# A change to a kernel

A Trainium2 kernel in Tile. Each change is traced through the code before it is run; then its result is given, and at the end why.

## The inputs

From the reference program:

~~~python
D_MODEL = 1024
BATCH = 1
SEQ = 1024
DEPTH = 1
GRID_W = 64
CTX_LEN = 256
N_MIXERS = 4
EPS = 1e-6
N_MOD = 6
FNET_GROUPS = 4
FNET_GROUP_DIM = D_MODEL // FNET_GROUPS
NA_HEADS = 16
NA_HEAD_DIM = D_MODEL // NA_HEADS
NA_WIN_ROWS = 8
NA_WIN_COLS = 16
SG_CHUNK = 128
SG_GROUPS = 4
SG_DIM = D_MODEL
SG_GROUP_DIM = SG_DIM // SG_GROUPS
ATT_HEADS = 16
ATT_KV_HEADS = 4
ATT_GROUP = ATT_HEADS // ATT_KV_HEADS
ATT_HEAD_DIM = D_MODEL // ATT_HEADS
ATT_Q_BLOCK = 128
ROPE_THETA = 10000.0
FFN_DIM = 2816
FFN_CONV = 3
kernel_name = "hybrid_interleaved_diffusion_trunk"
_drawn_inputs = setup_inputs
def setup_inputs(seed: int = 0) -> dict:
    key = jax.random.key(seed)
    ks = iter(jax.random.split(key, 32))
    D = D_MODEL
    inv = D ** -0.5
    n_a, n_b, n_c, n_d = (_layers_using(m) for m in range(N_MIXERS))
    qkv_dim = (ATT_HEADS + 2 * ATT_KV_HEADS) * ATT_HEAD_DIM
    return {
        "x": _normal(next(ks), (BATCH, SEQ, D), 1.0),
        "c": _normal(next(ks), (BATCH, D), 1.0),
        "ctx": _normal(next(ks), (BATCH, CTX_LEN, D), 1.0),
        "c_ctx": _normal(next(ks), (D,), 1.0),
        "w_mod": _normal(next(ks), (DEPTH, D, N_MOD * D), 0.5 * inv),
        "b_mod": _normal(next(ks), (DEPTH, N_MOD * D), 0.01),
        "g_norm_mix": 1.0 + _normal(next(ks), (DEPTH, D), 0.02),
        "g_norm_ffn": 1.0 + _normal(next(ks), (DEPTH, D), 0.02),
        "w_ffn_up": _normal(next(ks), (DEPTH, D, 2 * FFN_DIM), inv),
        "w_ffn_conv": _normal(next(ks), (DEPTH, FFN_CONV, FFN_DIM), FFN_CONV ** -0.5),
        "b_ffn_conv": _normal(next(ks), (DEPTH, FFN_DIM), 0.01),
        "w_ffn_down": _normal(next(ks), (DEPTH, FFN_DIM, D), FFN_DIM ** -0.5),
        "w_fnet_out": _normal(next(ks), (n_a, D, D), inv),
        "w_na_qkv": _normal(next(ks), (n_b, D, 3 * D), inv),
        "na_rel_bias": _normal(next(ks), (n_b, NA_HEADS, 2 * NA_WIN_ROWS - 1, 2 * NA_WIN_COLS - 1), 0.1),
        "w_na_out": _normal(next(ks), (n_b, D, D), inv),
        "w_sg_in": _normal(next(ks), (n_c, D, 2 * SG_DIM), inv),
        "g_sg_v": 1.0 + _normal(next(ks), (n_c, SG_DIM), 0.02),
        "w_sg_spatial": _normal(next(ks), (n_c, SG_GROUPS, SG_CHUNK, SG_CHUNK), SG_CHUNK ** -0.5),
        "b_sg_spatial": 1.0 + _normal(next(ks), (n_c, SG_GROUPS, SG_CHUNK), 0.01),
        "w_sg_out": _normal(next(ks), (n_c, SG_DIM, D), SG_DIM ** -0.5),
        "w_att_qkv": _normal(next(ks), (n_d, D, qkv_dim), inv),
        "g_att_q": 1.0 + _normal(next(ks), (n_d, ATT_HEAD_DIM), 0.02),
        "g_att_k": 1.0 + _normal(next(ks), (n_d, ATT_HEAD_DIM), 0.02),
        "w_att_out": _normal(next(ks), (n_d, ATT_HEADS * ATT_HEAD_DIM, D), (ATT_HEADS * ATT_HEAD_DIM) ** -0.5),
        "g_final": 1.0 + _normal(next(ks), (D,), 0.02),
    }
def setup_inputs(seed=0):
    import zlib
    import numpy as np
    out = dict(_drawn_inputs(seed))
    spreads = {}
    factors = {'b_mod': 5.031, 'g_norm_mix': 8.0, 'g_norm_ffn': 8.0, 'b_ffn_conv': 47.9, 'g_final': 8.168}
    for name, (base, spread) in spreads.items():
        noise = np.random.default_rng([zlib.crc32(name.encode()), seed]).standard_normal(out[name].shape)
        drawn = base * np.exp(spread * noise) if base else spread * noise
        out[name] = jnp.asarray(drawn.astype(out[name].dtype))
    for name, factor in factors.items():
        out[name] = (out[name] * factor).astype(out[name].dtype)
    return out
~~~

## The kernel

This version passes the check below.

~~~python
from contextlib import ExitStack
import numpy as np
import concourse.bass as bass
import concourse.tile as tile
from concourse import mybir
from concourse._compat import with_exitstack
F32 = mybir.dt.float32
F32R = mybir.dt.float32r
AF = mybir.ActivationFunctionType
ALU = mybir.AluOpType
PSUM = bass.MemoryType.PSUM
D = 1024
L = 1024
KT = 8
NCH = 22
EPS = 1e-6
V_BMOD, V_GMIX, V_GFFN, V_GFIN, V_W0, V_W1, V_W2, V_BC, V_C, V_SEL = 0, 48, 56, 64, 72, 94, 116, 138, 160, 168
NV = 171
K_CS, K_SL, K_ID = 0, 512, 544
NK = 672
@with_exitstack
def fourier_ffn_kernel(ctx: ExitStack, tc: tile.TileContext, xf, xs, xt, cb, wmod, vecs, cst, ml, sp, wfa, wfb, wfl, wup,
                       wdn, out):
    nc = tc.nc
    P = 128
    const = ctx.enter_context(tc.tile_pool(name="const", bufs=1, reuse_waits="tile"))
    psum = ctx.enter_context(tc.tile_pool(name="psum", bufs=1, reuse_waits="tile", space=PSUM))
    def bank(name):
        return psum.tile([P, 512], F32, tag="b", bufs=6, name=name)
    def small(name):
        return psum.tile([P, 512], F32, tag="m", bufs=2, name=name)
    vec = const.tile([P, NV], F32, name="vec")
    mods = const.tile([P, 6, KT], F32, name="mods")
    G1 = const.tile([P, KT], F32, name="G1")
    G2 = const.tile([P, KT], F32, name="G2")
    ngt1 = const.tile([P, KT], F32, name="ngt1")
    ones = const.tile([P, P], F32, name="ones")
    nc.vector.memset(ones, 1.0)
    mhalf = const.tile([P, 16], F32, name="mhalf")
    nc.vector.memset(mhalf, -0.5)
    ident = const.tile([P, P], F32, name="ident")
    wu0 = ctx.enter_context(tc.tile_pool(name="wu0", bufs=1, reuse_waits="tile"))
    wm = ctx.enter_context(tc.tile_pool(name="wm", bufs=1, reuse_waits="tile", side="right"))
    pq_pool = tc.tile_pool(name="pq", bufs=1, reuse_waits="tile", side="right")
    pq = pq_pool.__enter__()
    xp_pool = tc.tile_pool(name="xp", bufs=1, reuse_waits="tile", side="right")
    xp = xp_pool.__enter__()
    ck_pool = tc.tile_pool(name="ck", bufs=1, reuse_waits="tile")
    ck = ck_pool.__enter__().tile([P, K_ID], F32, name="ck")
    st_pool = tc.tile_pool(name="stage", bufs=1, reuse_waits="tile")
    st = st_pool.__enter__()
    xst = st.tile([36, D], F32, name="xst")
    spt = st.tile([36, D], F32, name="spt")
    junk0 = st.tile([P, D], F32, name="junk0")
    xraw = [None] * 8
    for k in (1, 3, 5, 7, 0, 2, 4, 6):
        xraw[k] = st.tile([P, D], F32, name=f"xr{k // 4}{k % 4}")
    nc.sync.dma_start(out=xst, in_=xs)
    crow = st.tile([1, D], F32, name="crow")
    nc.sync.dma_start(out=crow, in_=cb)
    cps = [small(f"c{x}") for x in range(2)]
    for x in range(2):
        nc.tensor.matmul(cps[x], lhsT=ones[0:1, :], rhs=crow[:, 512 * x:512 * x + 512], start=True, stop=True)
    for k in range(8):
        nc.sync.dma_start(out=xraw[k], in_=xf[k])
    nc.sync.dma_start(out=spt, in_=sp)
    mls = [xp.tile([P, 512], F32, name=f"mls{i}") for i in range(3)]
    for i in range(3):
        nc.sync.dma_start(out=mls[i], in_=ml[i])
    nc.sync.dma_start(out=vec, in_=vecs)
    nc.sync.dma_start(out=ident, in_=cst[:, K_ID:K_ID + P])
    silc = const.tile([P, D], F32, name="silc")
    sil32 = xp.tile([P, KT, 32], F32, name="sil32")
    nc.gpsimd.memset(sil32, 0.0)
    def stage(name):
        return wm.tile([P, D], F32, tag="wm", bufs=3, name=name)
    loads = [0]
    def wm_load(s, n, late=False):
        if late or loads[0] % 7 < 3:
            t = stage(f"wm{s}{n}")
        else:
            t = wu0.tile([P, D], F32, tag="wu", bufs=4, name=f"wm{s}{n}")
        loads[0] += 1
        nc.sync.dma_start(out=t, in_=wmod[s, n])
        return t
    def mod_bias(s, src):
        nc.vector.tensor_tensor(out=mods[:, s, :], in0=src, in1=vec[:, V_BMOD + 8 * s:V_BMOD + 8 * s + 8], op=ALU.add)
    def mod_tiles(s, lo, hi, late=False):
        for n in range(lo, hi):
            t = wm_load(s, n, late)
            nc.vector.tensor_tensor_reduce(out=t, in0=t, in1=silc, scale=1.0, scalar=0.0, op0=ALU.mult, op1=ALU.add,
                                           accum_out=mods[:, s, n:n + 1])
    def mod_section(s, late=False):
        mod_tiles(s, 0, KT, late)
        mod_bias(s, mods[:, s, :])
    def mod_section_pe(s):
        rows = [small(f"gr{s}{x}") for x in range(2)]
        for q in range(2):
            tiles = []
            for j in range(4):
                if (q, j) == (1, 3):
                    nc.sync.dma_start(out=ck, in_=cst[:, :K_ID])
                tiles.append(wm_load(s, 4 * q + j))
            for x in range(2):
                for j in range(4):
                    nc.tensor.matmul(rows[x][32 * j:32 * j + 32, :], lhsT=sil32[:, 4 * q + j, :],
                                     rhs=tiles[j][:, 512 * x:512 * x + 512], start=(q == 0), stop=(q == 1))
        row = xp.tile([P, D], F32, name=f"row{s}")
        for x in range(2):
            nc.scalar.copy(out=row[:, 512 * x:512 * x + 512], in_=rows[x])
        ps = small(f"gps{s}")
        for n in range(KT):
            nc.tensor.matmul(ps[:, n:n + 1], lhsT=row[:, n * P:(n + 1) * P], rhs=vec[:, V_SEL:V_SEL + 1],
                             start=True, stop=True)
        return ps
    ss = const.tile([P, 9], F32, name="ss")
    rr = const.tile([P, 9], F32, name="rr")
    def rstd_cols(lo, hi, power):
        nc.vector.tensor_scalar(out=rr[:, lo:hi], in0=ss[:, lo:hi], scalar1=1.0 / D, scalar2=EPS,
                                op0=ALU.mult, op1=ALU.add)
        nc.gpsimd.tensor_tensor(out=rr[:, lo:hi], in0=rr[:, lo:hi], in1=power, op=ALU.pow)
    se, de, so, do = (xp.tile([P, D], F32, name=n) for n in ("se", "de", "so", "do"))
    oe, oo = ([xp.tile([P, D], F32, name=f"{n}{i}") for i in range(2)] for n in ("oe", "oo"))
    nc.vector.memset(ss, 1.0)
    def square_sum(i, f):
        src, acc = xraw[4 * i + f], ss[:, 4 * i + f:4 * i + f + 1]
        if f in ((1, 3), (0, 1))[i]:
            junk = st.tile([P, D], F32, tag="z2", bufs=1, name=f"junk{i}{f}")
            nc.vector.tensor_tensor_reduce(out=junk, in0=src, in1=src, scale=1.0, scalar=0.0, op0=ALU.mult,
                                           op1=ALU.add, accum_out=acc)
        else:
            nc.scalar.activation(out=junk0, in_=src, func=AF.Square, accum_out=acc)
    xsr = xp.tile([36, D], F32R, name="xsr")
    spr = xp.tile([36, D], F32R, name="spr")
    halves = (slice(0, 512), slice(512, D))
    ws = {}
    def scaled(i, cs_):
        for f in (0, 2):
            x = xraw[4 * i + f]
            nc.scalar.activation(out=x[:, cs_], in_=x[:, cs_], func=AF.Copy, scale=rr[:, 4 * i + f:4 * i + f + 1])
    def pairs(i, cs_, name, op):
        for n, f in ((name, 0), (name + "2", 2)):
            t = ws[i, n] = st.tile([P, D], F32, tag=n, bufs=1 + (name == "w"), name=f"{n}{i}{cs_.start}")[:, cs_]
            nc.vector.scalar_tensor_tensor(out=t, in0=xraw[4 * i + f + 1][:, cs_],
                                           scalar=rr[:, 4 * i + f + 1:4 * i + f + 2], in1=xraw[4 * i + f][:, cs_],
                                           op0=ALU.mult, op1=op)
    def fold(eng, out, x, y, cs_, op):
        eng.tensor_tensor(out=out[:, cs_], in0=x, in1=y, op=op)
    def odd(i, cs_):
        w, w2 = ws[i, "w"], ws[i, "w2"]
        fold(nc.gpsimd, oe[i], w2, w, cs_, ALU.subtract)
        fold(nc.gpsimd, oo[i], w, w2, cs_, ALU.add)
    def even(i, cs_):
        z, z2 = ws[i, "z"], ws[i, "z2"]
        fold(nc.vector, xraw[4 * i], z, z2, cs_, ALU.add)
        fold(nc.vector, xraw[4 * i + 2], z, z2, cs_, ALU.subtract)
    def both(eng, cs_, f, s_, d_):
        x, y = xraw[f][:, cs_], xraw[4 + f][:, cs_]
        fold(eng, s_, x, y, cs_, ALU.add)
        fold(eng, d_, x, y, cs_, ALU.subtract)
    manual = ExitStack()
    manual.enter_context(tc.manual_schedule(engines={nc.vector.engine}))
    with tc.manual_schedule(engines={nc.gpsimd.engine, nc.scalar.engine}):
        nc.scalar.activation(out=junk0[:36], in_=xst, func=AF.Square, accum_out=ss[:36, 8:9])
        rstd_cols(8, 9, mhalf[:, :1])
        nc.scalar.activation(out=xsr, in_=xst, func=AF.Copy, scale=rr[:36, 8:9])
        nc.vector.scalar_tensor_tensor(out=xsr[32:36], in0=xst[32:36], scalar=rr[32:36, 8:9],
                                       in1=xsr[32:36].bitcast(F32), op0=ALU.mult, op1=ALU.subtract)
        for f in range(4):
            square_sum(0, f)
        rstd_cols(0, 4, mhalf[:, :4])
        full = slice(0, D)
        scaled(0, full)
        for f in range(4):
            square_sum(1, f)
        nc.scalar.copy(out=spr, in_=spt)
        nc.scalar.activation(out=sil32[:, :, 0], in_=vec[:, V_C:V_C + KT], func=AF.Silu)
        pairs(0, full, "w", ALU.subtract)
        fold(nc.gpsimd, oe[0], ws[0, "w2"], ws[0, "w"], full, ALU.subtract)
        rstd_cols(4, 8, mhalf[:, :4])
        fold(nc.gpsimd, oo[0], ws[0, "w"], ws[0, "w2"], full, ALU.add)
        pairs(0, full, "z", ALU.add)
        even(0, full)
        for x, cs_ in enumerate(halves):
            scaled(1, cs_)
            pairs(1, cs_, "w", ALU.subtract)
            odd(1, cs_)
            pairs(1, cs_, "z", ALU.add)
            even(1, cs_)
            both(nc.vector, cs_, 0, se, de)
            both(nc.vector if x else nc.gpsimd, cs_, 2, so, do)
        for x in range(2):
            nc.scalar.activation(out=silc[:, 512 * x:512 * x + 512], in_=cps[x], func=AF.Silu)
    st_pool.__exit__(None, None, None)
    gps1 = mod_section_pe(1)
    ac_pool = tc.tile_pool(name="ac", bufs=1, reuse_waits="tile")
    acp = ac_pool.__enter__()
    ac = [acp.tile([P, 1026], F32, name=f"ac{dt}") for dt in range(KT)]
    dgl = acp.tile([P, KT, 32], F32, name="dgl")
    pst = {}
    def step1_odd(dt, i):
        ds_ = slice(dt * P, (dt + 1) * P)
        if i == 0:
            pst[dt] = bank(f"po{dt}")
            nc.tensor.matmul(pst[dt], lhsT=xsr[:, ds_], rhs=spr[:, 512:], start=True, stop=False)
        for t, c0 in ((oe[i], 0), (oo[i], 256)):
            nc.tensor.matmul(pst[dt][:, c0:c0 + 256], lhsT=t[:, ds_], rhs=mls[i][:, c0:c0 + 256], start=False,
                             stop=(i == 1 and c0 > 0))
        if i == 1:
            nc.scalar.copy(out=ac[dt][:, 2:].rearrange("p (a b) -> p a b", b=512)[:, :, 256:],
                           in_=pst[dt].rearrange("p (a b) -> p a b", b=256))
    def step1_even(dt):
        ds_ = slice(dt * P, (dt + 1) * P)
        ps = bank(f"pe{dt}")
        nc.tensor.matmul(ps, lhsT=xsr[:, ds_], rhs=spr[:, :512], start=True, stop=False)
        for t, o, n, c0 in ((se, 0, 129, 0), (de, 1, 128, 129), (so, 257, 128, 257), (do, 258, 127, 385)):
            nc.tensor.matmul(ps[:, o:o + 2 * n - 1:2], lhsT=t[:, ds_], rhs=mls[2][:, c0:c0 + n], start=False,
                             stop=(t is do))
        nc.gpsimd.memset(ac[dt][:, 257:258], 0.0)
        nc.gpsimd.memset(ac[dt][:, 514:515], 0.0)
        nc.scalar.copy(out=ac[dt][:, 0:257], in_=ps[:, :257])
        nc.scalar.copy(out=ac[dt][:, 515:770], in_=ps[:, 257:])
    for dt in range(3):
        step1_odd(dt, 0)
    for dt in range(KT):
        step1_odd(dt, 1)
        step1_even(dt)
        if dt + 3 < KT:
            step1_odd(dt + 3, 0)
    mod_tiles(0, 0, 5)
    mod_bias(1, gps1[:, :KT])
    nc.vector.scalar_tensor_tensor(out=G1, in0=mods[:, 1, :], scalar=1.0, in1=vec[:, V_GMIX:V_GMIX + 8],
                                   op0=ALU.add, op1=ALU.mult)
    nc.vector.tensor_tensor(out=dgl, in0=ck[:, K_SL:K_SL + 32].unsqueeze(1).broadcast_to([P, KT, 32]),
                            in1=G1.unsqueeze(2).broadcast_to([P, KT, 32]), op=ALU.mult)
    dg = [acp.tile([P, 256], F32, name=f"dg{dt}") for dt in range(KT)]
    for dt in range(KT):
        i = dt % 2
        nc.scalar.activation(out=dg[dt], in_=ck[:, K_CS + 256 * i:K_CS + 256 * i + 256], func=AF.Copy,
                             scale=G1[:, dt:dt + 1])
    mod_tiles(0, 5, 8)
    mod_bias(0, mods[:, 0, :])
    sh1k = const.tile([P, KT], F32, name="sh1k")
    nc.vector.tensor_scalar(out=sh1k, in0=mods[:, 0, :], scalar1=float(L), scalar2=None, op0=ALU.mult)
    xp_pool.__exit__(None, None, None)
    wr_pool = tc.tile_pool(name="wr", bufs=1, reuse_waits="tile", side="right")
    wr = wr_pool.__enter__()
    wx_pool = tc.tile_pool(name="wx", bufs=1, reuse_waits="tile", side="right")
    wx = wx_pool.__enter__()
    W = [[wr.tile([P, 2, D], F32R, name=f"w{g}{x}") for x in "hl"] for g in range(4)]
    wl = wr.tile([P, D], F32R, name="wl")
    units = {}
    def w_prep(k):
        if k >= 16:
            return
        q, g = divmod(k, 4)
        qs = slice(q * 256, q * 256 + 256)
        u = units[k] = wx.tile([P, 3, 256], F32, tag="u", bufs=8, name=f"u{q}{g}")
        nc.sync.dma_start(out=u[:, 0], in_=wfa[g][:, qs])
        nc.sync.dma_start(out=u[:, 2], in_=wfb[g][:, qs])
        nc.gpsimd.tensor_tensor(out=u[:, 1], in0=u[:, 0], in1=u[:, 2], op=ALU.add)
        nc.gpsimd.tensor_tensor(out=u[:, 0], in0=u[:, 0], in1=u[:, 2], op=ALU.subtract)
        nc.scalar.copy(out=W[g][0][:, :, qs], in_=u[:, 0:2])
    def w_lo(*ks, eng=nc.vector):
        for k in ks:
            q, g = divmod(k, 4)
            qs = slice(q * 256, q * 256 + 256)
            hi, lo = W[g]
            eng.tensor_tensor(out=lo[:, :, qs], in0=units[k][:, 0:2], in1=hi[:, :, qs].bitcast(F32),
                                    op=ALU.subtract)
            w_prep(k + 8)
    def w_last(q):
        qs = slice(q * 256, q * 256 + 256)
        wlt = wx.tile([P, 256], F32, tag="wlt", name=f"wlt{q}")
        wlh = wx.tile([P, 256], F32R, tag="wlh", name=f"wlh{q}")
        nc.sync.dma_start(out=wlt, in_=wfl[:, qs])
        nc.scalar.copy(out=wlh, in_=wlt)
        nc.vector.scalar_tensor_tensor(out=wl[:, qs], in0=wlh.bitcast(F32), scalar=vec[:, V_SEL + 1:V_SEL + 2],
                                       in1=wlt, op0=ALU.mult, op1=ALU.add)
    mod_tiles(2, 0, 3)
    for k in range(8):
        w_prep(k)
    ph = [pq.tile([P, 514], F32R, name=f"ph{g}") for g in range(4)]
    pl = [pq.tile([P, 514], F32R, name=f"pl{g}") for g in range(4)]
    qh = [pq.tile([P, 512], F32R, name=f"qh{g}") for g in range(4)]
    ql = [pq.tile([P, 512], F32R, name=f"ql{g}") for g in range(4)]
    p1 = pq.tile([P, 514], F32R, name="p1")
    def split(ps, n, hi, lo, c0):
        nc.scalar.copy(out=hi[:, c0:c0 + n], in_=ps[:, :n])
        nc.vector.tensor_tensor(out=lo[:, c0:c0 + n], in0=ps[:, :n], in1=hi[:, c0:c0 + n].bitcast(F32),
                                op=ALU.subtract)
    l0, l1 = bank("s2l0"), bank("s2l1")
    for i in range(2):
        for ps, n, c0 in ((l0, 258, 0), (l1, 256, 258)):
            for g in range(4):
                dt = 2 * g + i
                nc.tensor.matmul(ps[32 * g:32 * g + 32, :n], lhsT=dgl[:, dt, :], rhs=ac[dt][:, c0:c0 + n],
                                 start=(i == 0), stop=(i == 1 and ps is l1))
    for i in range(2):
        for g in range(4):
            nc.tensor.matmul(l0[32 * g:32 * g + 32, 0:1], lhsT=ck[:, K_SL:K_SL + 32],
                             rhs=sh1k[:, 2 * g + i:2 * g + i + 1], start=False, stop=(i == 1))
    w_lo(0, 1, 2, 3)
    w_last(0)
    mod_tiles(2, 3, 4)
    for ps, n, c0 in ((l0, 258, 0), (l1, 256, 258)):
        p1h = acp.tile([P, 258], F32R, tag="p1h", bufs=1, name=f"p1h{c0}")
        nc.scalar.copy(out=p1h[:, :n], in_=ps[:, :n])
        nc.vector.scalar_tensor_tensor(out=p1[:, c0:c0 + n], in0=p1h[:, :n].bitcast(F32),
                                       scalar=vec[:, V_SEL + 2:V_SEL + 3], in1=ps[:, :n], op0=ALU.mult, op1=ALU.add)
    def gate1():
        mod_tiles(2, 6, 8)
        mod_bias(2, mods[:, 2, :])
        nc.vector.tensor_scalar(out=ngt1, in0=mods[:, 2, :], scalar1=-1.0, scalar2=None, op0=ALU.mult)
    between = [lambda: (w_lo(4, 5, 6, 7, eng=nc.gpsimd), mod_tiles(2, 4, 5)), lambda: mod_tiles(2, 5, 6), gate1,
               lambda: (w_last(1), w_lo(8, 9, 10, 11, eng=nc.gpsimd), mod_tiles(4, 0, 2))]
    for g in range(4):
        p0, p1_, pq_ = bank(f"s2p0_{g}"), bank(f"s2p1_{g}"), bank(f"s2q_{g}")
        for ps, n, c0, k0 in ((p0, 258, 0, 0), (p1_, 256, 258, 0), (pq_, 512, 514, 128)):
            for i in range(2):
                dt = 2 * g + i
                nc.tensor.matmul(ps[:, :n], lhsT=dg[dt][:, k0:k0 + P], rhs=ac[dt][:, c0:c0 + n],
                                 start=(i == 0), stop=(i == 1 and ps is not p0))
            if ps is p0:
                for i in range(2):
                    nc.tensor.matmul(p0[:, 0:1], lhsT=ck[:, K_CS + 256 * i:K_CS + 256 * i + P],
                                     rhs=sh1k[:, 2 * g + i:2 * g + i + 1], start=False, stop=(i == 1))
        split(p0, 258, ph[g], pl[g], 0)
        split(p1_, 256, ph[g], pl[g], 258)
        split(pq_, 512, qh[g], ql[g], 0)
        between[g]()
    ac_pool.__exit__(None, None, None)
    ck_pool.__exit__(None, None, None)
    hp = ctx.enter_context(tc.tile_pool(name="hp", bufs=1, reuse_waits="tile"))
    ha = hp.tile([P, KT, L], F32, name="ha")
    h = [ha[:, dt] for dt in range(KT)]
    tmp = ctx.enter_context(tc.tile_pool(name="tmp", bufs=1, reuse_waits="tile"))
    a2h, a2l = [[None] * 8, [None] * 8], [[None] * 8, [None] * 8]
    def square(acc, src, dt, n, new):
        sq = new() if dt else acc
        nc.scalar.activation(out=sq[:, :n], in_=src, func=AF.Square)
        return sq
    def add_to(acc, sq, n, eng):
        if sq is not acc:
            eng.tensor_tensor(out=acc[:, :n], in0=acc[:, :n], in1=sq[:, :n], op=ALU.add)
    t2 = lambda: tmp.tile([P, 512], F32, tag="t2", bufs=2, name="sq")
    def rstd_col(acc, n):
        q = n // P
        ps = small("ssps")
        for j in range(q):
            nc.tensor.matmul(ps[:, j:j + 1], lhsT=acc[:, j * P:(j + 1) * P], rhs=ones[:, 0:1], start=True, stop=True)
        r = tmp.tile([P, 4], F32, tag="r", bufs=2, name="r")
        nc.vector.tensor_scalar(out=r[:, :q], in0=ps[:, :q], scalar1=1.0 / D, scalar2=EPS, op0=ALU.mult, op1=ALU.add)
        with tc.high_priority():
            nc.gpsimd.tensor_tensor(out=r[:, :q], in0=r[:, :q], in1=mhalf[:, :q], op=ALU.pow)
        return r
    def rstd_diag(r, n, diag):
        for j in range(n // P):
            nc.vector.tensor_scalar(out=diag[:, j * P:(j + 1) * P], in0=ident, scalar1=r[:, j:j + 1], scalar2=None,
                                    op0=ALU.mult)
    def rstd_row(n, diag):
        rb = small("rb")
        nc.tensor.matmul(rb[:, :n], lhsT=ones, rhs=diag[:, :n], start=True, stop=True)
        return rb
    def rstd_bcast(acc, n, diag):
        rstd_diag(rstd_col(acc, n), n, diag)
        return rstd_row(n, diag)
    sacc, ssq = {}, {}
    def fnet_block(blk, then):
        n = 258 if blk == 0 else 256
        pc, qc = (0, 0) if blk == 0 else (258, 256)
        o = 512 * blk
        nl = 257 if blk == 0 else 256
        acc = sacc[blk] = tmp.tile([P, 512], F32, tag="sacc", bufs=1, name=f"sacc{blk}")
        for dt in range(KT):
            ds_ = slice(dt * P, (dt + 1) * P)
            pw, qw = bank(f"pw{blk}{dt}"), bank(f"qw{blk}{dt}")
            k = 0
            for ps, s, ah, al, m, c0 in ((pw, 1, ph, pl, n, pc), (qw, 0, qh, ql, 256, qc)):
                for g in range(4):
                    wh, wlo = W[g][0][:, s], W[g][1][:, s]
                    for x, (lh, rh) in enumerate(((wh, ah[g]), (wh, al[g]), (wlo, ah[g]))):
                        nc.tensor.matmul(ps[:, :m], lhsT=lh[:, ds_], rhs=rh[:, c0:c0 + m],
                                         start=(g == 0 and x == 0), stop=(s == 0 and g == 3 and x == 2))
                if s == 1:
                    nc.tensor.matmul(ps[:, :m], lhsT=wl[:, ds_], rhs=p1[:, c0:c0 + m], start=False, stop=True)
            gp, gn = mods[:, 2, dt:dt + 1], ngt1[:, dt:dt + 1]
            hd = h[dt]
            def upd(dst, src, sc):
                nc.vector.scalar_tensor_tensor(out=dst, in0=src, scalar=sc, in1=dst, op0=ALU.mult, op1=ALU.add)
            first = 1 - blk
            cnt = 256 - first
            rev = lambda t: (t[:, 255:0:-1] if first else t[:, 255::-1])[:, :cnt]
            nc.scalar.activation(out=hd[:, o:o + nl], in_=pw[:, :nl], func=AF.Copy, scale=gp)
            nc.scalar.activation(out=hd[:, o + nl:o + 512], in_=rev(pw), func=AF.Copy, scale=gp)
            upd(hd[:, o:o + 256], qw[:, :256], gn)
            upd(hd[:, o + nl:o + 512], rev(qw), gp)
            nc.gpsimd.dma_start(out=hd[:, o:o + 512], in_=xt[dt][:, o:o + 512], accum_op=ALU.add)
            ssq[blk, dt] = square(acc, hd[:, o:o + 512], dt, 512, t2)
            then(dt)
    def stat(blk, dt):
        add_to(sacc[blk], ssq[blk, dt], 512, nc.gpsimd)
    def norm2(blk, rb, ts, dts=range(KT)):
        o = 512 * blk
        def low(dt):
            nc.vector.scalar_tensor_tensor(out=a2l[blk][dt], in0=ts(dt), scalar=mods[:, 3, dt:dt + 1],
                                           in1=a2h[blk][dt].bitcast(F32), op0=ALU.add, op1=ALU.subtract)
        for dt in dts:
            t = ts(dt)
            nc.vector.scalar_tensor_tensor(out=t, in0=h[dt][:, o:o + 512], scalar=G2[:, dt:dt + 1], in1=rb,
                                           op0=ALU.mult, op1=ALU.mult)
            nc.scalar.activation(out=a2h[blk][dt], in_=t, func=AF.Identity, bias=mods[:, 3, dt:dt + 1])
            if dt:
                low(dt - 1)
        if dts and dt == KT - 1:
            low(dt)
    manual.enter_context(tc.manual_schedule(engines={nc.gpsimd.engine}))
    def while_even(dt):
        if dt > 1:
            stat(0, dt - 2)
        if dt < 4:
            if dt:
                w_lo(*((12,), (13, 14), (15,))[dt - 1])
            mod_tiles(4, 2 + dt, 3 + dt)
        elif dt < 6:
            mod_tiles(4, 2 + dt, 3 + dt)
            mod_tiles(3, dt - 4, dt - 3)
        else:
            mod_tiles(3, dt - 4, dt - 3)
        if dt in (1, 3):
            w_last(2 + dt // 2)
        if dt == 5:
            mod_bias(4, mods[:, 4, :])
            nc.vector.scalar_tensor_tensor(out=G2, in0=mods[:, 4, :], scalar=1.0, in1=vec[:, V_GFFN:V_GFFN + 8],
                                           op0=ALU.add, op1=ALU.mult)
    fnet_block(0, while_even)
    wx_pool.__exit__(None, None, None)
    a2_pool = ctx.enter_context(tc.tile_pool(name="a2e", bufs=1, reuse_waits="tile"))
    for dt in range(KT):
        a2h[0][dt] = a2_pool.tile([P, 512], F32R, name=f"a2h0_{dt}")
        a2l[0][dt] = a2_pool.tile([P, 512], F32R, name=f"a2l0_{dt}")
    def load_up_hi(n):
        raw = stage(f"wur{n}")
        if n == 3:
            hi = fp.tile([P, D], F32R, tag="wdh", bufs=3, name=f"wuh{n}")
            lo = fp.tile([P, D], F32R, tag="wdl", bufs=3, name=f"wul{n}")
        else:
            pool, bufs = (fp, 2) if n % 3 == 2 else (wu0, 4)
            hi = pool.tile([P, D], F32R, tag="wu", bufs=bufs, name=f"wuh{n}")
            lo = pool.tile([P, D], F32R, tag="wu", bufs=bufs, name=f"wul{n}")
        nc.sync.dma_start(out=raw, in_=wup[n])
        nc.scalar.copy(out=hi, in_=raw)
        return raw, hi, lo
    def load_up_lo(raw, hi, lo):
        nc.vector.tensor_tensor(out=lo, in0=raw, in1=hi.bitcast(F32), op=ALU.subtract)
        return hi, lo
    def load_up(n):
        return load_up_lo(*load_up_hi(n))
    ups = {}
    even, tb = [], []
    even_t = lambda dt: tb[0][:, 512 * (dt % 2):512 * (dt % 2) + 512]
    def while_odd(dt):
        if dt == 0:
            stat(0, 6)
            stat(0, 7)
        if dt < 2:
            mod_tiles(3, 4 + 2 * dt, 6 + 2 * dt)
            if dt == 1:
                ups[0, 0], ups[0, 1] = load_up_hi(0), load_up_hi(1)
        elif dt == 2:
            mod_bias(3, mods[:, 3, :])
            even.append(rstd_col(sacc[0], 512))
        elif dt == 3:
            tb.append(stage("tb"))
            diag = tb[0][:, 512:]
            ups[0, 0] = load_up_lo(*ups[0, 0])
            rstd_diag(even[0], 512, diag)
            even.append(rstd_row(512, diag))
        else:
            norm2(0, even[1], even_t, {4: (), 5: (0, 1), 6: (2, 3), 7: (4, 5)}[dt])
        if dt > 1:
            stat(1, dt - 2)
        if dt == 7:
            ups[0, 1] = load_up_lo(*ups[0, 1])
            norm2(0, even[1], even_t, (6, 7))
    fnet_block(1, while_odd)
    wr_pool.__exit__(None, None, None)
    pq_pool.__exit__(None, None, None)
    fp = ctx.enter_context(tc.tile_pool(name="ffn", bufs=1, reuse_waits="tile", side="right"))
    for dt in range(KT):
        a2h[1][dt] = fp.tile([P, 512], F32R, name=f"a2h1_{dt}")
        a2l[1][dt] = fp.tile([P, 512], F32R, name=f"a2l1_{dt}")
    def load_dn(c):
        raw = stage(f"wdr{c}")
        (th, tl), bufs = (("wu", "wu"), 2) if c == NCH - 1 else (("wdh", "wdl"), 3)
        hi = fp.tile([P, D], F32R, tag=th, bufs=bufs, name=f"wdh{c}")
        lo = fp.tile([P, D], F32R, tag=tl, bufs=bufs, name=f"wdl{c}")
        nc.sync.dma_start(out=raw, in_=wdn[c * P:(c + 1) * P, :])
        nc.scalar.copy(out=hi, in_=raw)
        nc.vector.tensor_tensor(out=lo, in0=raw, in1=hi.bitcast(F32), op=ALU.subtract)
        return hi, lo
    def up_group(w, blk, name, new=bank):
        hi, lo = w
        ps = new(name)
        for dt in range(KT):
            ds_ = slice(dt * P, (dt + 1) * P)
            for x, (lh, rh) in enumerate(((hi, a2h[blk][dt]), (hi, a2l[blk][dt]), (lo, a2h[blk][dt]))):
                nc.tensor.matmul(ps, lhsT=lh[:, ds_], rhs=rh, start=(dt == 0 and x == 0),
                                 stop=(dt == KT - 1 and x == 2))
        return ps
    def gate(c, gps, vps):
        col = lambda base: vec[:, base + c:base + c + 1]
        u = []
        for blk in range(2):
            t = tmp.tile([P, 512], F32, tag="t2", bufs=2, name=f"cv{blk}")
            own, oth = gps[blk], gps[1 - blk]
            nc.scalar.activation(out=t, in_=own, func=AF.Identity, scale=col(V_W1), bias=col(V_BC))
            full, part = (V_W2, V_W0) if blk == 0 else (V_W0, V_W2)
            nc.vector.scalar_tensor_tensor(out=t, in0=oth, scalar=col(full), in1=t, op0=ALU.mult, op1=ALU.add)
            d, s = (slice(1, 512), slice(0, 511)) if blk == 0 else (slice(0, 511), slice(1, 512))
            nc.vector.scalar_tensor_tensor(out=t[:, d], in0=oth[:, s], scalar=col(part), in1=t[:, d],
                                           op0=ALU.mult, op1=ALU.add)
            nc.scalar.activation(out=t, in_=t, func=AF.Silu)
            nc.vector.tensor_tensor(out=t, in0=t, in1=vps[blk], op=ALU.mult)
            uh = fp.tile([P, 512], F32R, tag=f"uh{blk}", bufs=4, name=f"uh{c}{blk}")
            ul = fp.tile([P, 512], F32R, tag=f"ul{blk}", bufs=4, name=f"ul{c}{blk}")
            nc.scalar.copy(out=uh, in_=t)
            nc.vector.tensor_tensor(out=ul, in0=t, in1=uh.bitcast(F32), op=ALU.subtract)
            u.append((uh, ul))
        return u
    def down_mm(us, wds, dt, blk, ps, c0=0, m=512):
        ds_ = slice(dt * P, (dt + 1) * P)
        n = len(us)
        for j in range(n):
            (uh, ul), (hi, lo) = us[j][blk], wds[j]
            for x, (lh, rh) in enumerate(((hi, uh), (hi, ul), (lo, uh))):
                nc.tensor.matmul(ps, lhsT=lh[:, ds_], rhs=rh[:, c0:c0 + m], start=(j == 0 and x == 0),
                                 stop=(j == n - 1 and x == 2))
    def down_add(ps, dt, o, m):
        hd = h[dt][:, o:o + m]
        nc.vector.scalar_tensor_tensor(out=hd, in0=ps, scalar=mods[:, 5, dt:dt + 1], in1=hd, op0=ALU.mult,
                                       op1=ALU.add)
        return hd
    def down_group(us, wds, dt, blk):
        ps = small("dn")
        down_mm(us, wds, dt, blk, ps)
        down_add(ps, dt, 512 * blk, 512)
    order = [(dt, blk) for blk in range(2) for dt in range(KT)]
    pend = []
    prev = None
    for p in range(NCH // 2):
        cs = (2 * p, 2 * p + 1)
        us, wds = [], []
        def one(c, kind, blk):
            key = (c, kind)
            if key not in ups:
                ups[key] = load_up(2 * c + kind)
            if blk is None:
                return None
            return up_group(ups[key], blk, f"u{c}_{kind}_{blk}", small if (c, blk) == (1, 1) else bank)
        def interleave(n):
            for _ in range(min(n, len(pend))):
                down_group(prev[0], prev[1], *pend.pop(0))
        res = {}
        if p == 0:
            seq = [(c, k, b) for b in range(2) for c in cs for k in range(2)]
        else:
            seq = [(c, k, b) for c in cs for k in range(2) for b in range(2)]
        for i, (c, k, b) in enumerate(seq):
            res[c, k, b] = one(c, k, b)
            if p == 0 and i == 0:
                stat(1, 6)
                stat(1, 7)
                rb1 = rstd_bcast(sacc[1], 512, t2())
                one(cs[0], 1, None)
                one(cs[1], 0, None)
                one(cs[1], 1, None)
                t1 = [t2(), t2()]
                norm2(1, rb1, lambda dt: t1[dt % 2])
                manual.close()
                mod_section(5, late=True)
            interleave(2 if p < NCH // 2 - 1 or i < 6 else 1)
            if i in ((5, 7) if p == 0 else (3, 7)):
                c = cs[len(us)]
                us.append(gate(c, [res[c, 0, 0], res[c, 0, 1]], [res[c, 1, 0], res[c, 1, 1]]))
                wds.append(load_dn(c))
        interleave(2)
        assert not pend
        prev = (us, wds)
        pend = list(order)
    parts = ((0, 0, 512), (1, 0, 256), (1, 256, 256))
    accs = [wu0.tile([P, D], F32, tag="wu", bufs=4, name=f"facc{b}") for b in range(3)]
    diags = [wu0.tile([P, D], F32, tag="wu", bufs=4, name="fdiag0"), accs[1][:, 512:], accs[2][:, 512:]]
    rings = [lambda: stage("sq"), lambda: stage("sq"), t2]
    sqs, rs, rbs = {}, {}, {}
    gfin = lambda dt: vec[:, V_GFIN + dt:V_GFIN + dt + 1]
    def last_down(b, dt):
        blk, c0, m = parts[b]
        ps = bank("dn")[:, :m]
        down_mm(prev[0], prev[1], dt, blk, ps, c0, m)
        hd = down_add(ps, dt, 512 * blk + c0, m)
        sqs[b, dt] = square(accs[b], hd, dt, m, rings[b])
        if b == 0:
            nc.scalar.activation(out=hd, in_=hd, func=AF.Copy, scale=gfin(dt))
    def last_add(b, dt):
        add_to(accs[b], sqs[b, dt], parts[b][2], nc.gpsimd if b == 1 else nc.vector)
    def last_col(b):
        rs[b] = rstd_col(accs[b], parts[b][2])
    def last_diag(b):
        rstd_diag(rs[b], parts[b][2], diags[b])
    def last_row(b):
        rbs[b] = rstd_row(parts[b][2], diags[b])
        if b == 0:
            nc.scalar.copy(out=diags[0][:, 512:], in_=rbs[0])
    def last_norm(b, dts):
        blk, c0, m = parts[b]
        o = 512 * blk + c0
        for dt in dts:
            hd = h[dt][:, o:o + m]
            if b == 0:
                nc.gpsimd.tensor_tensor(out=hd, in0=hd, in1=diags[0][:, 512:], op=ALU.mult)
            else:
                nc.vector.scalar_tensor_tensor(out=hd, in0=hd, scalar=gfin(dt), in1=rbs[b][:, :m], op0=ALU.mult,
                                               op1=ALU.mult)
            if dt % 2:
                nc.sync.dma_start(out=out[dt - 1:dt + 1, :, o:o + m].rearrange("k p l -> p k l"),
                                  in_=ha[:, dt - 1:dt + 1, o:o + m])
    with tc.manual_schedule(engines={nc.tensor.engine, nc.vector.engine, nc.gpsimd.engine}):
        for dt in range(KT):
            last_down(0, dt)
            if dt:
                last_add(0, dt - 1)
        for dt in range(KT):
            last_down(1, dt)
            if dt == 0:
                last_add(0, 7)
            elif dt == 3:
                last_col(0)
            elif dt == 5:
                last_diag(0)
            elif dt == 7:
                last_row(0)
            if dt:
                last_add(1, dt - 1)
        for dt in range(KT):
            last_down(2, dt)
            if dt:
                last_add(2, dt - 1)
            if dt == 0:
                last_add(1, 7)
                last_norm(0, (0, 1))
            elif dt == 3:
                last_col(1)
            elif dt == 6:
                last_diag(1)
            elif dt == 7:
                last_row(1)
                last_norm(0, (2, 3))
        last_norm(0, (4, 5))
        last_add(2, 7)
        last_col(2)
        last_norm(1, range(3))
        last_diag(2)
        last_row(2)
        last_norm(0, (6, 7))
        last_norm(1, range(3, KT))
        last_norm(2, range(KT))
def _consts():
    p, k = np.arange(128)[:, None], np.arange(256)[None, :]
    ml = np.zeros((3, 128, 512))
    for i, l in enumerate((p + 1, 255 - p)):
        t = 2 * np.pi * ((l * (2 * k + 1)) % 1024) / 1024
        ml[i] = np.concatenate([np.cos(t), -np.sin(t)], axis=1)
    t = lambda k: 2 * np.pi * (((p + 1) * 2 * k[None, :]) % 1024) / 1024
    ml[2] = np.concatenate([np.cos(t(np.arange(0, 257, 2))), np.cos(t(np.arange(1, 256, 2))),
                            np.sin(t(np.arange(1, 256, 2))), np.sin(t(np.arange(2, 256, 2)))], axis=1)
    sp = np.zeros((36, 1024))
    sg = (-1.0) ** np.arange(257)
    for r in (0, 32):
        sp[r:r + 2, 0:257] = 1
        sp[r + 2:r + 4, 0:257] = sg
        sp[r, 512:768] = 1
        sp[r + 1, 512:768] = -1
        sp[r + 2, 768:] = sg[:256]
        sp[r + 3, 768:] = -sg[:256]
    cst = np.zeros((128, NK))
    j = np.arange(128)[None, :]
    for i in range(2):
        d = (np.arange(128) + 128 * i)[:, None]
        cst[:, K_CS + 256 * i:K_CS + 256 * i + 128] = np.cos(2 * np.pi * ((d * j) % 256) / 256) / 512
        cst[:, K_CS + 256 * i + 128:K_CS + 256 * i + 256] = np.sin(2 * np.pi * ((d * j) % 256) / 256) / 512
    cst[:, K_SL:K_SL + 3] = ((-1.0) ** np.arange(128) / 512)[:, None]
    cst[:, K_ID:K_ID + 128] = np.eye(128)
    f = np.float32
    return ml.astype(f), sp.astype(f), cst.astype(f)
def _layout(inp):
    f = np.float32
    x = np.asarray(inp["x"])[0]
    xf = np.zeros((8, 128, D), f)
    for i, l in enumerate((np.arange(1, 129), np.arange(255, 128, -1))):
        for j, t in enumerate((l, 512 + l, 512 - l, 1024 - l)):
            xf[4 * i + j, :len(l)] = x[t]
    xs = np.zeros((36, D), f)
    xs[0:4] = xs[32:36] = x[[0, 512, 256, 768]]
    eo = np.concatenate([np.arange(0, L, 2), np.arange(1, L, 2)])
    xt = np.ascontiguousarray(x.T[:, eo]).reshape(KT, 128, L)
    col = lambda v: np.asarray(v).reshape(-1, 128).T
    p32 = np.arange(128) % 32
    masks = np.stack([p32 == 0, -1.0 * (p32 == 1), -1.0 * (p32 == 2)], axis=1).astype(f)
    conv = np.asarray(inp["w_ffn_conv"])[0]
    vecs = np.concatenate([col(inp["b_mod"]), col(inp["g_norm_mix"]), col(inp["g_norm_ffn"]),
                           col(inp["g_final"]), col(conv[0]), col(conv[1]), col(conv[2]), col(inp["b_ffn_conv"]), col(inp["c"]),
                           masks], axis=1)
    wf = np.asarray(inp["w_fnet_out"])[0].reshape(4, 256, D)
    wfa = wf[:, :128]
    wfb = np.zeros((4, 128, D), f)
    wfb[:, 1:] = wf[:, :128:-1]
    wfl = np.zeros((128, D), f)
    for g in range(4):
        wfl[32 * g:32 * g + 3] = wf[g, 128]
    wu = np.asarray(inp["w_ffn_up"])[0].reshape(KT, 128, 2, NCH, 128)
    wu = wu.transpose(3, 2, 1, 0, 4).reshape(2 * NCH, 128, D)
    wm = np.ascontiguousarray(np.asarray(inp["w_mod"])[0].T).reshape(6, KT, 128, D)
    wm[1] = np.asarray(inp["w_mod"])[0][:, D:2 * D].reshape(KT, 128, D)
    ml, sp, cst = _consts()
    return {"xf": xf, "xs": xs, "xt": xt, "cb": np.asarray(inp["c"]), "wmod": wm, "vecs": vecs, "cst": cst, "ml": ml,
            "sp": sp, "wfa": wfa, "wfb": wfb, "wfl": wfl, "wup": wu, "wdn": np.asarray(inp["w_ffn_down"])[0]}
def kernel(**inputs):
    import concourse.bacc as bacc
    from concourse.bass_utils import run_bass_kernel_spmd
    nc = bacc.Bacc("TRN2", target_bir_lowering=False, num_devices=1)
    arrays, args = {}, []
    for name, a in _layout(inputs).items():
        a = np.ascontiguousarray(a)
        arrays[f"in_{name}"] = a
        args.append(nc.dram_tensor(f"in_{name}", a.shape, mybir.dt.from_np(a.dtype), kind="ExternalInput").ap())
    args.append(nc.dram_tensor("out_0", (KT, 128, L), F32, kind="ExternalOutput").ap())
    with tile.TileContext(nc, schedule_with_timeline_sim=True) as tc:
        fourier_ffn_kernel(tc, *args)
    r = run_bass_kernel_spmd(nc, [arrays], core_ids=[0])
    got = r.results[0]["out_0"].reshape(D, 2, 512)
    return np.ascontiguousarray(got.transpose(2, 1, 0)).reshape(1, L, D)
~~~

## The check

Each version is built for the chip and then run in the instruction-level simulator with its race detector on. The run must end, and the outputs must be finite and agree with the reference within bounds. A version can fail by a data race, a semaphore race, a deadlock, NaN or inf, wrong values, a read of memory that it has not written, or a refusal by the build. The simulator fills memory that was never written with NaN and refuses most reads of bytes that still belong to an earlier tile. Tile gives a tile its slot at its first write; tiles of one tag take their slots in the order in which the code first writes them, while other ready work may be reordered; a deadlock over slots is found when the kernel is built. The race detector takes semaphore waits and drains, with what follows from them, as order. Queue order serves between TensorE's matmuls and transposes, except in the row-tile case below; on another engine it does not order a compute instruction's write after an earlier compute instruction's read, whatever the distance. It also counts as data races, when nothing orders them, two engines on one PSUM bank and 32-partition quadrant, reads included; two matmuls from different row tiles of one tiling mode into one bank and quadrant; and two Pool instructions in which different Q7 cores both read or both write the same 16 partitions, the cores being counted from each operand's start partition. A wait on an engine's compute instruction covers its earlier compute instructions. Most reads of SBUF or PSUM bytes last written under another tensor's name are refused, padding included.

## Change 1, to the kernel above

~~~diff
--- before.py
+++ after.py
@@ -55,15 +55,16 @@
     xraw = [None] * 8
     for k in (1, 3, 5, 7, 0, 2, 4, 6):
         xraw[k] = st.tile([P, D], F32, name=f"xr{k // 4}{k % 4}")
-    nc.sync.dma_start(out=xst, in_=xs)
     crow = st.tile([1, D], F32, name="crow")
     nc.sync.dma_start(out=crow, in_=cb)
+    nc.sync.dma_start(out=xst, in_=xs)
     cps = [small(f"c{x}") for x in range(2)]
     for x in range(2):
         nc.tensor.matmul(cps[x], lhsT=ones[0:1, :], rhs=crow[:, 512 * x:512 * x + 512], start=True, stop=True)
     for k in range(8):
         nc.sync.dma_start(out=xraw[k], in_=xf[k])
-    nc.sync.dma_start(out=spt, in_=sp)
+        if k == 3:
+            nc.sync.dma_start(out=spt, in_=sp)
     mls = [xp.tile([P, 512], F32, name=f"mls{i}") for i in range(3)]
     for i in range(3):
         nc.sync.dma_start(out=mls[i], in_=ml[i])
@@ -124,7 +125,7 @@
     nc.vector.memset(ss, 1.0)
     def square_sum(i, f):
         src, acc = xraw[4 * i + f], ss[:, 4 * i + f:4 * i + f + 1]
-        if f in ((1, 3), (0, 1))[i]:
+        if i == 0 and f % 2:
             junk = st.tile([P, D], F32, tag="z2", bufs=1, name=f"junk{i}{f}")
             nc.vector.tensor_tensor_reduce(out=junk, in0=src, in1=src, scale=1.0, scalar=0.0, op0=ALU.mult,
                                            op1=ALU.add, accum_out=acc)
@@ -169,18 +170,20 @@
         for f in range(4):
             square_sum(0, f)
         rstd_cols(0, 4, mhalf[:, :4])
-        full = slice(0, D)
-        scaled(0, full)
-        for f in range(4):
+        nc.scalar.copy(out=spr, in_=spt)
+        square_sum(1, 0)
+        for cs_ in halves:
+            scaled(0, cs_)
+        for f in range(1, 4):
             square_sum(1, f)
-        nc.scalar.copy(out=spr, in_=spt)
         nc.scalar.activation(out=sil32[:, :, 0], in_=vec[:, V_C:V_C + KT], func=AF.Silu)
-        pairs(0, full, "w", ALU.subtract)
-        fold(nc.gpsimd, oe[0], ws[0, "w2"], ws[0, "w"], full, ALU.subtract)
-        rstd_cols(4, 8, mhalf[:, :4])
-        fold(nc.gpsimd, oo[0], ws[0, "w"], ws[0, "w2"], full, ALU.add)
-        pairs(0, full, "z", ALU.add)
-        even(0, full)
+        for x, cs_ in enumerate(halves):
+            pairs(0, cs_, "w", ALU.subtract)
+            odd(0, cs_)
+            pairs(0, cs_, "z", ALU.add)
+            even(0, cs_)
+            if x == 0:
+                rstd_cols(4, 8, mhalf[:, :4])
         for x, cs_ in enumerate(halves):
             scaled(1, cs_)
             pairs(1, cs_, "w", ALU.subtract)
@@ -420,7 +423,7 @@
             stat(0, dt - 2)
         if dt < 4:
             if dt:
-                w_lo(*((12,), (13, 14), (15,))[dt - 1])
+                w_lo(*((), (12, 13), (14, 15))[dt - 1])
             mod_tiles(4, 2 + dt, 3 + dt)
         elif dt < 6:
             mod_tiles(4, 2 + dt, 3 + dt)
@@ -451,8 +454,8 @@
         nc.sync.dma_start(out=raw, in_=wup[n])
         nc.scalar.copy(out=hi, in_=raw)
         return raw, hi, lo
-    def load_up_lo(raw, hi, lo):
-        nc.vector.tensor_tensor(out=lo, in0=raw, in1=hi.bitcast(F32), op=ALU.subtract)
+    def load_up_lo(raw, hi, lo, eng=nc.vector):
+        eng.tensor_tensor(out=lo, in0=raw, in1=hi.bitcast(F32), op=ALU.subtract)
         return hi, lo
     def load_up(n):
         return load_up_lo(*load_up_hi(n))
@@ -474,6 +477,7 @@
             tb.append(stage("tb"))
             diag = tb[0][:, 512:]
             ups[0, 0] = load_up_lo(*ups[0, 0])
+            ups[0, 1] = load_up_lo(*ups[0, 1], eng=nc.gpsimd)
             rstd_diag(even[0], 512, diag)
             even.append(rstd_row(512, diag))
         else:
@@ -481,7 +485,6 @@
         if dt > 1:
             stat(1, dt - 2)
         if dt == 7:
-            ups[0, 1] = load_up_lo(*ups[0, 1])
             norm2(0, even[1], even_t, (6, 7))
     fnet_block(1, while_odd)
     wr_pool.__exit__(None, None, None)
@@ -579,15 +582,15 @@
                 norm2(1, rb1, lambda dt: t1[dt % 2])
                 manual.close()
                 mod_section(5, late=True)
-            interleave(2 if p < NCH // 2 - 1 or i < 6 else 1)
+            interleave(2 if p < NCH // 2 - 1 else i < 2)
             if i in ((5, 7) if p == 0 else (3, 7)):
                 c = cs[len(us)]
                 us.append(gate(c, [res[c, 0, 0], res[c, 0, 1]], [res[c, 1, 0], res[c, 1, 1]]))
                 wds.append(load_dn(c))
-        interleave(2)
+        interleave(2 if p < NCH // 2 - 1 else KT)
         assert not pend
-        prev = (us, wds)
-        pend = list(order)
+        before, prev = prev, (us, wds)
+        pend = order[:KT] if p == NCH // 2 - 2 else list(order)
     parts = ((0, 0, 512), (1, 0, 256), (1, 256, 256))
     accs = [wu0.tile([P, D], F32, tag="wu", bufs=4, name=f"facc{b}") for b in range(3)]
     diags = [wu0.tile([P, D], F32, tag="wu", bufs=4, name="fdiag0"), accs[1][:, 512:], accs[2][:, 512:]]
@@ -597,13 +600,14 @@
     def last_down(b, dt):
         blk, c0, m = parts[b]
         ps = bank("dn")[:, :m]
-        down_mm(prev[0], prev[1], dt, blk, ps, c0, m)
+        us, wds = (before[0] + prev[0], before[1] + prev[1]) if blk else prev
+        down_mm(us, wds, dt, blk, ps, c0, m)
         hd = down_add(ps, dt, 512 * blk + c0, m)
         sqs[b, dt] = square(accs[b], hd, dt, m, rings[b])
         if b == 0:
             nc.scalar.activation(out=hd, in_=hd, func=AF.Copy, scale=gfin(dt))
     def last_add(b, dt):
-        add_to(accs[b], sqs[b, dt], parts[b][2], nc.gpsimd if b == 1 else nc.vector)
+        add_to(accs[b], sqs[b, dt], parts[b][2], nc.vector)
     def last_col(b):
         rs[b] = rstd_col(accs[b], parts[b][2])
     def last_diag(b):
@@ -634,36 +638,36 @@
             last_down(1, dt)
             if dt == 0:
                 last_add(0, 7)
+            elif dt == 1:
+                last_col(0)
             elif dt == 3:
-                last_col(0)
+                last_diag(0)
             elif dt == 5:
-                last_diag(0)
-            elif dt == 7:
                 last_row(0)
             if dt:
                 last_add(1, dt - 1)
+        last_norm(0, range(4))
         for dt in range(KT):
             last_down(2, dt)
             if dt:
                 last_add(2, dt - 1)
             if dt == 0:
                 last_add(1, 7)
-                last_norm(0, (0, 1))
+            elif dt == 1:
+                last_col(1)
+                last_norm(0, range(4, KT))
             elif dt == 3:
-                last_col(1)
-            elif dt == 6:
                 last_diag(1)
-            elif dt == 7:
+            elif dt == 5:
                 last_row(1)
-                last_norm(0, (2, 3))
-        last_norm(0, (4, 5))
+            if dt > 4:
+                last_norm(1, (dt - 5,))
         last_add(2, 7)
         last_col(2)
-        last_norm(1, range(3))
+        last_norm(1, range(3, 6))
         last_diag(2)
         last_row(2)
-        last_norm(0, (6, 7))
-        last_norm(1, range(3, KT))
+        last_norm(1, range(6, KT))
         last_norm(2, range(KT))
 def _consts():
     p, k = np.arange(128)[:, None], np.arange(256)[None, :]
~~~

### Trace

1. The hunks in order.
 - (a) `crow` DMA moves before `xst`; `spt` DMA moves after `xraw[3]`.
 - (b) `square_sum`: i=1 now wholly on ScalarE through `junk0`; tag "z2" now has only junk01 and junk03 before the pairs.
 - (c) The manual block: `spr` copy earlier; i=0 is folded in halves; tags "w", "w2", "z", "z2"; `rstd_cols(4, 8)` between halves.
 - (d) `w_lo` in `while_even` goes from (12),(13,14),(15) to (),(12,13),(14,15).
 - (e) `load_up_lo` takes `eng`; the low half of ups[0,1] goes to Pool at dt 3.
 - (f) The last p's interleave; `before`; `pend = order[:KT]` after p=9.
 - (g) `last_down` with four-chunk chains for blk 1; `last_add` all on VectorE.
 - (h) The tail order of `last_col`, `last_diag`, `last_row` and `last_norm`.

2. Hunk (a): does any consumer precede its DMA? `xst` is first read by the Square in the manual block and `spt` by the `spr` copy, both later in code. The cps matmul reads `crow` after its DMA. Closed; only queue order moves.

3. Hunk (b): `junk0` is written by xst's Square on 36 partitions and by six square sums, all ScalarE. It is a write after write on one engine with Tile's tracking, and it is never read. `ss` columns 4 to 7 are written by ScalarE; the memset of `ss` precedes in code. Closed.

4. Hunk (c), slots. "w" and "w2": bufs = `1 + (name == "w")`, evaluated with name "w" for both n, so 2 each; "z" and "z2" have 1 each. Sequence on "w": w00, w0512, w10, w1512, four generations. w10 waits for the release of w00, whose readers are the Pool folds of `odd(0, first)`. Sequence on "z2": junk01, junk03, z2 at (0,0), (0,512), (1,0), (1,512). Each z is read by the `even` that directly follows on VectorE.
 Tile allocates on the full [P, D] tile but only a half is written and read, which is also how i=1 did it before. `ws[i, n]` is overwritten only after odd/even have consumed it within the half. `full` is no longer defined: its remaining uses were `scaled(0, full)`, `pairs`, `fold` and `even`, all replaced. `gate` defines its own `full`.

5. Hunk (c), deadlock on manual order. VectorE order: junk01, junk03, rstd_cols(0,4) scale, pairs w(0,h0), z, even, rstd_cols(4,8) scale, pairs(0,h1), and so on. Pool order: pow(8), pow(0:4), odd(0,h0), pow(4:8), odd(0,h1), odd(1,h0), both, odd(1,h1).
 No cycle. `spr` waits for `spt`, a plain DMA. `sil32` needs `vec`, also a plain DMA.

6. Hunk (c), data. Does `even(0, h0)` overwrite xraw[0] and xraw[2] that h1 still needs? `fold` writes `out[:, cs_]`, so h0 columns only; square_sum(0, f) ran before `scaled` and reads the whole tile, a write after read across engines that Tile tracks. `both` reads xraw[f] and xraw[4+f] after even(1). The old oe[0] was w2−w and oo[0] w+w2; `odd(0, cs_)` computes the same with `cs_`. Is `odd` legal? SBUF on Pool, yes. Values match.

7. Hunk (d): dt=1 calls `w_lo()` with no keys, a no-op. W[g][1] for k=12..15 is quarter q=3, columns 768..1023, first read at dt 6. k=12,13 is written at dt=2 and 14,15 at dt=3. `w_prep(k+8)` returns for k≥16; unit 12..15 preps came from w_lo(4..7). Their "u" slots, bufs 8, were released by w_lo(4..7). `w_last(2)` at dt=1 and `w_last(3)` at dt=3 are unchanged. Closed.

8. Hunk (e). `load_up_hi(1)` at dt=1 makes raw wur1 in stage tag "wm" (3 slots) with hi and lo in wu0 (n=1, pool wu0). At dt=3 `tb` is stage'd first: the stages are wm3 tiles (late False), then wur0, wur1, tb. The wm3 section is done at dt=1, so slots are wur0, wur1, tb: three in all, with tb first written by `rstd_diag` or norm2. Then the next stage is wur for c=0 kind 1... ups[0,0] and ups[0,1] exist; the next is `load_up(2)`. It needs the release of wur0, done at dt 3.
 The low half on Pool: `raw`, `hi` and `lo` in SBUF, subtract, hi bitcast to F32. `lo` is F32R as an output of a Pool tensor_tensor, as in `w_lo(..., eng=nc.gpsimd)`, which writes F32R `lo`. Manual Pool order: stat(0,7), the accumulating DMA for each dt, `pow` of rstd_col at dt 2, then this subtract at dt 3, then stat(1,1). Does any Pool predecessor wait on it? The subtract needs only wur1's DMA and the hi copy on ScalarE. hi's wu0 slot: tag "wu" 4 buffers, holding wu* loads; hi0, lo0, hi1, lo1 take four. Their earlier holders are mod tiles consumed by VectorE, including section 3's last tiles at dt=1, prior in VectorE order. lo1's first write moved earlier than norm2, still after hi1, in code order. Closed.

9. Hunk (f), counts. interleave gets `i < 2`, so True/False is min(True, len(pend)) = 1 or 0; `range(True)` is legal. At p=9 the end sets `pend = order[:KT]`, eight blk-0 groups of prev = pair 9. At p=10: i=0 and 1 pop one each, the rest 0, then `interleave(KT)` takes min(8, 6)=6. `assert not pend` holds. For p≤9: 8 × 2 = 16 plus 2; pend empties. `before` = pair 9, `prev` = pair 10. `pend` at p=10 becomes list(order), never consumed. p=10's loop sets pend again after the assert, harmless.
 The remaining six groups are issued after both gates of p=10. Do they still have uh/ul? Tag "uh0" bufs 4: pair 9 holds two, pair 10 two. Full exactly; no later allocation. "wdh" bufs 3: pair 9 c=18,19 uses two, c=20 takes the third, and c=21 uses tag "wu" in fp, bufs 2. Does c=20's slot need release of c=17's? Pair 8's down groups are all issued in p=9. Fine.
 c=21 on "wu" in fp takes hi then lo, both slots of the tag, displacing load_up n with n%3==2: n = 41 last. n=41 is c=20 kind 1, whose up_groups are done at i=3. No wait on a later item.

10. Could pair 9's long life to the tail block anything? wu0 "wu" 4 slots take n=42 and 43 (42%3=0, 43%3=1), then facc0, facc1, facc2 and fdiag0. None overlaps wdh. Stage tag: sq rings. `wdr21` releases after its low half. Closed.

11. Hunk (g): blk 1 chains run over us = before+prev, n=4, start at j=0 x=0, stop at j=3 x=2; 12 matmuls into `bank("dn")[:, :m]`. h blk 1 has thereby pairs 0..8 added by pend, and 9 and 10 here; blk 0 has pairs 0..9 by p=10 and prev here. Every pair is counted once. `before[0] + prev[0]` concatenates lists, and `prev` for blk 0 is a tuple that unpacks. Closed for values.

12. Hunk (h), tensor order is manual: rows and cols sit between down chains. `last_row(0)` is at dt 5, diag at 3, col at 1. `last_col(0)` reads accs[0] after last_add(0,7) at dt 0; VectorE order is add(0,7), add(1,1)? At dt 1: last_col's tensor_scalar waits for the PE small matmul and comes before last_add(1,1). sq ring: b=0 and b=1 share stage with 3 slots, b=2 uses "t2" bufs 2. Square for (1,2) needs slots; add order keeps up, since add(1,dt-1) is issued right after last_down(1,dt).
 PE "m" banks: two smalls; ssps0, rb0, ssps1, rb1, ssps2, rb2. rb0 is released after ScalarE copy to diags[0]. rb1 needs ssps0's slot... alternating: ssps1 reuses ssps0, rb1 reuses rb0 or whichever is freed; ssps2 reuses ssps1; rb2 must reuse a slot: rb1 is read by last_norm(1) through its last dt, while ssps2 is freed by `tensor_scalar`, which precedes diag. rb2 can take ssps2's slot, so no wait on norm(1, 6..7) that follows in VectorE order. The old order had the same need.

13. Is there a bad wait of VectorE on rb1? At dt=5 order is last_down, last_add(2,4), last_row(1) on PE, last_norm(1,0). PE at dt=6 needs a bank from "b" (6), freed by down_add on VectorE, which follows; last_norm(1,0) needs only rb1, already in PE order. No cycle.

14. The output DMA for b=1 at dt odd: last_norm(1,(1,)) writes out[0:2] after dt 0 and 1 are normed. For b=0, last_norm(0, range(4)) and range(4,KT) cover all eight; b=1: 0,1,2 then 3..5 then 6,7; b=2 all. diags[0][:, 512:] is written by ScalarE in last_row(0) before. diags[1] = accs[1][:, 512:]: written at last_diag(1), dt 3, after last_col(1) at dt 1; disjoint columns from the accumulated 256.
 `last_add(1, 7)` precedes col(1) at dt 1. `last_add(2, 7)` precedes col(2). Pool's manual order: pow(0), norm(0, 0..3), then pow(1) at dt 1, then norm 4..7, then pow(2). `high_priority` does not break manual order, and pow(1) depends on VectorE, PE and ScalarE items issued earlier.

15. Races: add_to on VectorE for b=1 has sq from ScalarE and acc first written by ScalarE, semaphore-tracked. The accumulated bank for `last_down` has TensorE write, VectorE read under Tile's bank-level dependencies. Two Pool neighbours with different partition starts do not arise: all new Pool operands start at partition 0 across 128.

16. No suspicion has stayed open. The riskiest new accesses are the tail's reads of pair 9's `uh`, `ul` and weights; bufs=4 for "uh"/"ul" and 3+1 on the weight tags hold them. The next risk is the slot order in the new half folds, closed by w's two buffers. The forecast is a pass, with residual doubt on slot timing in the manual parts.

Verdict before the run: it passes the check (chance of passing: 80 in 100).

### Result

The version passed the check.

## Why change 1 passed

A near version read memory that it had not written, or went out of bounds:

~~~text
RuntimeError: Attempt to read data for sbuf tensor crow_102 (id: 26) accessed memory that's uninitialized
~~~

From that version to this one:

~~~diff
--- before.py
+++ after.py
@@ -56,6 +56,7 @@
     for k in (1, 3, 5, 7, 0, 2, 4, 6):
         xraw[k] = st.tile([P, D], F32, name=f"xr{k // 4}{k % 4}")
+    crow = st.tile([1, D], F32, name="crow")
+    nc.sync.dma_start(out=crow, in_=cb)
     nc.sync.dma_start(out=xst, in_=xs)
-    crow = st.tile([1, D], F32, name="crow")
     cps = [small(f"c{x}") for x in range(2)]
     for x in range(2):
@@ -65,6 +66,4 @@
         if k == 3:
             nc.sync.dma_start(out=spt, in_=sp)
-        if k == 3:
-            nc.sync.dma_start(out=crow, in_=cb)
     mls = [xp.tile([P, 512], F32, name=f"mls{i}") for i in range(3)]
     for i in range(3):
~~~

The move that the near run tests is in the opening loads. `crow` is filled only by `nc.sync.dma_start(out=crow, in_=cb)`, and its only reader is the pair of matmuls into `cps[x]` with `rhs=crow[:, 512 * x:512 * x + 512]`. This version moves that DMA relative to `xst`, but it still stands above the `for x in range(2)` loop, so each matmul depends on a write already traced and waits for it.

The near version put the same DMA under `if k == 3:` in the `xraw` loop, below those matmuls in the code. A dependency follows the order in which the code issues the accesses, so the matmuls had no earlier write to wait for. The message names `crow_102` as uninitialized. It does not name the reading instruction, but the code has no other reader of `crow`.

`spt` could move under `k == 3` because its first read, `nc.scalar.copy(out=spr, in_=spt)`, is issued much later.

The deciding rule comes from the code order, and the message bears it out. For the rest the trace checked orders and counts, and the pass agrees with them: two buffers each for `w` and `w2`, four each for `uh` and `ul`, and eight queued blk 0 groups in the last pair, popped as one, one and six.

On a chip. No chip run of this version is shown, and a pass in the simulator leaves that open.

The trace in hindsight. The forecast was right. Step 2 decided the place that the near run shows: "The cps matmul reads `crow` after its DMA." It gave that one clause and did not say what a later DMA would do. Step 13 is wrong in one clause: it says that the `down_add` that frees the bank for dt 6 follows `last_norm(1, 0)`. Tag "b" has six banks, and the `down_add`s of dt 0 to 5 all stand before that norm in VectorE order, so its conclusion of no cycle holds all the more. Recounted: step 3's six square sums are 2 for i=0 and 4 for i=1; step 9's 1 + 1 + 6 is 8; step 11's chain is 4 chunks times 3, or 12 matmuls, and each pair is added once per blk.

The result settles, for the simulator, the doubt about slots in the manual parts (steps 4, 5, 8 and 12). Step 5's VectorE list leaves out the `xst` work that comes first, and the step leaves out that squares (1,1..3) stand behind `scaled(0)` on ScalarE, which waits for pow(0:4); neither closes a cycle. No step rested on left-out lines.

To carry over. When a change moves an input DMA within the opening loads, check that it still stands in the code above the first instruction that reads the tile; a read issued before the write has nothing to wait for.
